# A change to a kernel

A Trainium2 kernel in Tile. Each change is traced through the code before it is run; then its result is given, and at the end why.

## The inputs

From the reference program:

~~~python
D_MODEL = 1024
BATCH = 1
SEQ = 256
DEPTH = 2
HEAD_DIM = 64
CONV_CH = 512
CONV_K = 3
FOX_HEADS = 8
FOX_WIDTH = FOX_HEADS * HEAD_DIM
EVEN_IN = 3 * CONV_CH + 3 * FOX_WIDTH + FOX_HEADS
Q_BLOCK = 128
NSA_GROUPS = 4
NSA_HPG = 4
NSA_HEADS = NSA_GROUPS * NSA_HPG
NSA_WIDTH = NSA_HEADS * HEAD_DIM
NSA_KV = NSA_GROUPS * HEAD_DIM
CMP_LEN = 32
CMP_STRIDE = 16
SLC_LEN = 64
SLC_TOPN = 16
WINDOW = 512
SLC_QCHUNK = 16
ODD_IN = NSA_WIDTH + 6 * NSA_KV + 3 * NSA_HEADS
REL_BUCKETS = 32
REL_MAX_DIST = 128
PEER_HEADS = 8
PEER_NKEYS = 128
PEER_EXPERTS = PEER_NKEYS * PEER_NKEYS
PEER_QDIM = 128
PEER_TOPK = 16
PEER_CHUNK = 128
N_EVEN = (DEPTH + 1) // 2
N_ODD = DEPTH // 2
EPS = 1e-6
NEG_INF = -1e30
FORCE_SCORE = 1e6
SSD_HEADS = 16
SSD_HEAD_DIM = 64
SSD_WIDTH = SSD_HEADS * SSD_HEAD_DIM
SSD_GROUPS = 4
SSD_STATE = 128
CONV_K_2 = 4
SSD_CHUNK = 128
CONV_DIM = SSD_WIDTH + 2 * SSD_GROUPS * SSD_STATE
ATT_HEADS = 16
ATT_HEAD_DIM = 64
ATT_WIDTH = ATT_HEADS * ATT_HEAD_DIM
def setup_inputs(seed=0):
    out = dict(first_inputs(seed))
    for name, value in second_inputs(seed + 1).items():
        if name != "x":
            out[name + "_2"] = value
    return out
def setup_inputs(seed=0):
    import zlib
    import numpy as np
    out = dict(_drawn_inputs(seed))
    spreads = {}
    factors = {'even_q_g': 7.801,
     'even_k_g': 7.219,
     'odd_b_gate': 8.0,
     'odd_q_g': 8.0,
     'odd_k_g': 8.0,
     'odd_cmp_pos': 3.285,
     'ffn1_norm_2': 4.248,
     'd_skip_2': 110.36,
     'ssd_norm_2': 14.15,
     'q_norm_2': 23.1,
     'k_norm_2': 101.307,
     'ffn2_norm_2': 6.113,
     'conv_b_2': 3.493,
     'dt_bias_2': 2.946,
     'a_log_2': 3.393}
    for name, (base, spread) in spreads.items():
        noise = np.random.default_rng([zlib.crc32(name.encode()), seed]).standard_normal(out[name].shape)
        drawn = base * np.exp(spread * noise) if base else spread * noise
        out[name] = jnp.asarray(drawn.astype(out[name].dtype))
    for name, factor in factors.items():
        out[name] = (out[name] * factor).astype(out[name].dtype)
    return out
~~~

## The kernel

This version passes the check below. Parts that the changes do not touch are left out, as marked.

~~~python
from contextlib import ExitStack
from itertools import chain
import numpy as np
import concourse.bacc as bacc
import concourse.bass as bass
import concourse.tile as tile
from concourse import mybir
from concourse.bass_utils import run_bass_kernel_spmd
F32 = mybir.dt.float32
F32R = mybir.dt.float32r
BF = mybir.dt.bfloat16
F16 = mybir.dt.float16
# ... lines 13 to 15 left out
OP = mybir.AluOpType
AX = mybir.AxisListType
PSUM = bass.MemoryType.PSUM
DRAM = bass.MemoryType.DRAM
T = 256
# ... lines 21 to 23 left out
NEG = -1e30
# ... lines 25 to 35 left out
CONST = {}
def _consts():
    at = 0
    for name, n in (("ident", 128), ("esel", 62), ("tval", 2), ("gsel", 7)):
        CONST[name] = (at, n)
        at += n
    return at
N_CONST = _consts()
class Net:
    def __init__(self, tc, io, ctx):
        self.tc, self.nc, self.io = tc, tc.nc, io
        self.keep = ctx.enter_context(tc.tile_pool(name="keep", bufs=1, reuse_waits="tile"))
        self.bufs = {}
        self.buffers(ctx, w_raw=2, w_hi=3, w_lo=3)
        self.nrm = ctx.enter_context(tc.tile_pool(name="norm", bufs=1, reuse_waits="tile"))
        self.first = ExitStack()
        self.dram = ctx.enter_context(tc.tile_pool(name="dram", bufs=1, space=DRAM))
        self.tmp = self.first.enter_context(tc.tile_pool(name="tmp", bufs=1, reuse_waits="tile"))
        self.nlo = 0
        self.pattern = "VVP"
        self.side = "right"
        self.ahead = None
        self.enter = None
        nc = self.nc
        k = self.keep
        self.silc = self.tmp.tile([128, D], F32, name="silc")
        cv = io["cvec"]
        nc.scalar.dma_start(self.silc, bass.AP(tensor=cv.tensor, offset=cv.offset, ap=[[0, 128], [1, D]]))
# ... lines 64 to 70 stand in the diff
        nc.vector.memset(self.eps, EPS)
        self.mods = k.tile([128, 96], F32, name="mods")
        self.mcol = k.tile([128, 32], F32, name="mcol")
        self.ones = k.tile([128, 1], F32, name="ones")
        nc.vector.memset(self.ones, 1.0)
        self.xh = k.tile([128, NB, T], F32R, name="xh")
        self.xl = k.tile([128, NB, T], F32R, name="xl")
        self.ident = self.c("ident")
        self.identr = k.tile([16, 16], F32R, name="identr")
        nc.vector.tensor_copy(self.identr, self.ident[:16, :16])
        self.esel = self.c("esel")
        self.gsel = self.c("gsel")
    def c(self, name):
        a, n = CONST[name]
        return self.cst[:, a:a + n]
    def s(self, name, i=None, n=1, p=128):
        a, w = SMALL[name]
        if i is None:
            return self.sm[:p, a:a + w]
        return self.sm[:p, a + i:a + i + n]
    def other(self):
        return "left" if self.side == "right" else "right"
    def buffers(self, ctx, **more):
        for name, n in more.items():
            pool = ctx.enter_context(self.tc.tile_pool(name=f"{name}{len(self.bufs)}", bufs=n, reuse_waits="tile"))
            self.bufs[name] = self.bufs.get(name, []) + [pool] * n
    def buffer(self, name, shape, dtype):
        pools = self.bufs[name]
# ... lines 99 to 111 left out
    def split(self, src, n=D):
        hi = self.buffer("w_hi", [128, D], F32R)
        lo = self.buffer("w_lo", [128, D], F32R)
        self.nc.scalar.activation(hi[:, :n], src, AF.Copy)
        self.sub(lo[:, :n], src, hi[:, :n].bitcast(F32))
        return hi, lo
    def units(self, ap):
# ... lines 119 to 122 left out
    def prefetch(self, ap):
        u = self.units(ap)
# ... lines 125 to 127 left out
    def stage_units(self, ap):
        u, self.ahead = self.ahead or self.units(ap), None
        return u
    def mm3(self, ps, wh, wl, xh, xl, start, stop):
        mm = self.nc.tensor.matmul
        mm(ps, wh, xh, start=start, stop=False, skip_group_check=True)
        mm(ps, wh, xl, start=False, stop=False, skip_group_check=True)
        mm(ps, wl, xh, start=False, stop=stop, skip_group_check=True)
# ... lines 136 to 143 left out
    def gemm_rows(self, pss, units, x=None):
        xh, xl = x or (self.xh, self.xl)
        for u in range(4):
            hi, lo = next(units)
            for cc in range(2):
                c = 2 * u + cc
                sl = slice(cc * 512, cc * 512 + 512)
                for tt in range(2):
                    ts = slice(tt * 128, tt * 128 + 128)
                    self.mm3r(pss[tt], xh[:, c, ts], xl[:, c, ts], hi[:, sl], lo[:, sl], c == 0, c == NB - 1)
    def mm3r(self, ps, xh, xl, wh, wl, start, stop):
        mm = self.nc.tensor.matmul
        mm(ps, xh, wh, start=start, stop=False, skip_group_check=True)
        mm(ps, xh, wl, start=False, stop=False, skip_group_check=True)
        mm(ps, xl, wh, start=False, stop=stop, skip_group_check=True)
# ... lines 159 to 176 left out
    def norm_start(self, a, ps):
        nc = self.nc
        if a is not None:
            self.sum = self.nrm.tile([128, T], F32, name="sum", bufs=2)
        def square(c):
            sq = self.sum if a is not None and c == 0 else self.nrm.tile([128, T], F32, name="sq", bufs=4)
            nc.scalar.activation(sq, self.x[:, c], AF.Square)
            if a is None:
                nc.tensor.matmul(ps, self.ones.to_broadcast([128, 128]), sq, start=c == 0, stop=c == NB - 1)
                if c == NB - 1:
                    self.r = self.rstd(self.nrm, ps, [128, T], D)
            elif c:
                nc.gpsimd.tensor_tensor(self.sum, self.sum, sq, op=OP.add)
        def block(c):
            if a is None:
                return square(c)
            nc.scalar.activation(self.xh[:, c], self.x[:, c], AF.Copy, scale=a(c))
# ... lines 194 to 199 left out
    def rms(self, ps):
        self.nc.tensor.matmul(ps, self.ones.to_broadcast([128, 128]), self.sum, start=True, stop=True)
        return self.rstd(self.nrm, ps, [128, T], D)
    def norm(self, a, b, blocks=range(NB)):
        nc = self.nc
        for c in blocks:
            t = self.nrm.tile([128, T], F32, name="sq", bufs=4)
# ... lines 207 to 210 left out
    def head_stat(self, tmp, ps, src, b, nb, w, start=None, stop=None):
        sq = self.nrm.tile([128, T], F32, name="sq", bufs=4)
        self.nc.scalar.activation(sq[:, :w], src, AF.Square)
        self.nc.tensor.matmul(ps, self.esel[:, 30 - 2 * b:30 - 2 * b + 2 * nb], sq[:, :w],
# ... lines 215 to 233 left out
    def ada_block(self, u, pool, bufs):
        nc = self.nc
        t = pool.tile([128, D], F32, name="ada", bufs=bufs)
        nc.sync.dma_start(t, self.io["ada"][u])
        nc.vector.scalar_tensor_tensor(t, t, 1.0, self.silc, op0=OP.mult, op1=OP.mult,
                                       accum_out=self.mods[:, u:u + 1])
    def ada(self, n):
        for _ in range(min(n, 96 - self.ada_at)):
            self.ada_block(self.ada_at, self.tmp, 2)
            self.ada_at += 1
# ... lines 244 to 267 left out
    def attend(self, W, ps, mult, vrow, pv, o):
# ... lines 269 to 283 left out
        pt = self.tp.tile([128, 512], F32, name="tp")
# ... lines 285 to 288 left out
        nc.scalar.activation(pts, pt[:, :384], AF.Copy)
        mm = nc.tensor.matmul
        mm(pv[o:o + 64, :], vrow[0], pts[:, 0:256], start=True, stop=False, skip_group_check=True)
        mm(pv[o:o + 64, 128:256], vrow[1], pts[:, 256:384], start=False, stop=True, skip_group_check=True)
    def parts(self, yh, yl, src):
        self.nc.scalar.activation(yh, src, AF.Copy)
        self.nc.vector.tensor_tensor(yl, src, yh.bitcast(F32), op=OP.subtract)
def even_mixer(E):
    nc, tc, io = E.nc, E.tc, E.io
    with ExitStack() as ctx:
        S = ctx.enter_context(tc.tile_pool(name="ev", bufs=1, reuse_waits="tile"))
        W = ctx.enter_context(tc.tile_pool(name="evw", bufs=2, reuse_waits="tile"))
        yh = S.tile([128, NB, T], F32R, name="yh")
        yl = S.tile([128, NB, T], F32R, name="yl")
        qk = S.tile([128, 8, T], F32, name="qk")
        units = E.stage_units(io["even_in"])
        with ExitStack() as ctx2:
            E.pattern = "P"
            A = ctx2.enter_context(tc.tile_pool(name="ada1", bufs=6, reuse_waits="tile"))
            acc = E.accs(ctx2.enter_context(tc.tile_pool(name="acc", bufs=1, space=PSUM, reuse_waits="tile")))
            if E.ada_at == 0:
                for c in range(NB):
                    E.ada_block(NB + c, A, 6)
                    E.ada_block(c, A, 6)
                    E.norm(*E.ada_norm(0, 0, c, 1), [c])
                    E.accum(acc, next(units), E.xh[:, c], E.xl[:, c], c == 0, c == NB - 1)
                E.ada_at = 2 * NB
            for u in range(8):
                nc.scalar.activation(qk[:, u], acc[u // 2][:, u % 2], AF.Copy)
        with ExitStack() as ctx2:
            at = ctx2.enter_context(tc.tile_pool(name="at", bufs=2, space=PSUM, reuse_waits="tile"))
            pvp = ctx2.enter_context(tc.tile_pool(name="pv", bufs=1, space=PSUM, reuse_waits="tile"))
            E.tp = ctx2.enter_context(tc.tile_pool(name="tp", bufs=1, space=PSUM, reuse_waits="tile"))
# ... lines 322 to 343 stand in the diff
            bf = E.s("b_f", 0, p=8)
            z = S.tile([8, T], F32, name="z")
            e = S.tile([8, T], F32, name="e")
            e1 = S.tile([8, T], F32, name="e1")
            l = S.tile([8, T], F32, name="l")
            one = S.tile([8, T], F32, name="one")
            nc.vector.memset(one, 1.0)
            nc.scalar.activation(z, ps[:8], AF.Abs, bias=bf)
            nc.scalar.activation(e, z, AF.Exp, scale=-1.0)
            nc.vector.tensor_scalar(z, ps[:8], bf, 0.0, op0=OP.add, op1=OP.min)
            log1p(E, l, e, e1)
            nc.vector.tensor_tensor(z, l, z, op=OP.subtract)
            cum = S.tile([8, 384], F32, name="cum")
            nc.vector.tensor_tensor_scan(cum[:, 128:], one, z, 0.0, op0=OP.mult, op1=OP.add)
            nc.vector.tensor_copy(cum[:, :128], cum[:, 128:256])
            for u in range(8):
                ps = at.tile([128, T], F32, name="at")
# ... lines 361 to 372 stand in the diff
                for hf in range(2):
                    h, o = 2 * blk + hf, 64 * hf
                    ps = at.tile([128, 384], F32, name="at")
                    m = nc.tensor.matmul
                    m(ps, E.ident[:8, h:h + 1].to_broadcast([8, 128]), cum, start=True, stop=False,
                      skip_group_check=True)
                    m(ps, identb, maskb, start=False, stop=False, skip_group_check=True)
                    m(ps[:, 0:128], qk[o:o + 64, blk, 0:128], qk[o:o + 64, 4 + blk, 0:128], start=False, stop=False,
                      skip_group_check=True)
                    m(ps[:, 128:384], qk[o:o + 64, blk, 128:256], qk[o:o + 64, 4 + blk], start=False, stop=True,
# ... lines 383 to 394 stand in the diff
                    elif k == 1:
                        u = W.tile([128, T], F32, name="u")
                        nc.vector.tensor_tensor(u, ps, cc, op=OP.mult)
                        cv = W.tile([128, T], F32, name="cv")
                        wcol = lambda j: E.s("conv_w", blk * 3 + j)
                        nc.vector.tensor_scalar(cv, u, wcol(2), None, op0=OP.mult)
                        for j in (1, 0):
                            d = 2 - j
                            nc.vector.scalar_tensor_tensor(cv[:, d:], u[:, :T - d], wcol(j), cv[:, d:], op0=OP.mult,
                                                           op1=OP.add)
                    else:
                        nc.vector.tensor_tensor(cv, ps, cv, op=OP.mult)
                        E.parts(yh[:, blk], yl[:, blk], cv)
        with tc.tile_pool(name="acc", bufs=1, space=PSUM, reuse_waits="tile") as ap:
            acc = E.accs(ap)
            units = E.units(io["even_out"])
            for k in range(8):
                E.accum(acc, next(units), yh[:, k], yl[:, k], k == 0, k == 7)
            E.pattern = "VVP"
            E.ada_add(16, 8)
            E.residual(acc, lambda n: E.mods[:, 16 + n:17 + n], ap, "norm_ps")
def log1p(E, out, e, t):
    nc = E.nc
    nc.vector.tensor_scalar(t, e, 1.0, None, op0=OP.add)
    nc.scalar.activation(out, t, AF.Ln)
    nc.vector.scalar_tensor_tensor(e, t, 1.0, e, op0=OP.subtract, op1=OP.subtract)
    nc.vector.reciprocal(t, t)
    nc.vector.tensor_tensor(e, e, t, op=OP.mult)
    nc.vector.tensor_tensor(out, out, e, op=OP.subtract)
def ffn(E, i, half):
    nc, tc, io = E.nc, E.tc, E.io
    with ExitStack() as ctx:
        W = ctx.enter_context(tc.tile_pool(name="ffw", bufs=2, reuse_waits="tile"))
        acc = E.accs(ctx.enter_context(tc.tile_pool(name="acc", bufs=1, space=PSUM, side=E.side, reuse_waits="tile")))
        mm = ctx.enter_context(tc.tile_pool(name="mm", bufs=4, space=PSUM, side=E.other(), reuse_waits="tile"))
        units = E.stage_units(io[f"ffn{half}_{i}"])
        NF = 22
        def drain(k, hh, hl):
            E.accum(acc, next(units), hh, hl, k == 0, k == NF - 1)
# ... lines 434 to 446 left out
        for k in range(NF):
            pg = mm.tile([128, T], F32, name="mm")
            pu = mm.tile([128, T], F32, name="mm")
            if k == 0:
                E.gemms([pg, pu], [next(units), next(units)])
# ... lines 452 to 454 left out
            E.gemm(pg, next(units))
            if k == 1:
                E.gemm(pu, next(units))
# ... lines 458 to 460 left out
            if k > 1:
                E.gemm(pu, next(units))
# ... lines 463 to 467 left out
def peer(E, l):
    nc, tc, io = E.nc, E.tc, E.io
# ... lines 470 to 472 left out
    with ExitStack() as ctx:
        K = ctx.enter_context(tc.tile_pool(name="pk", bufs=1, reuse_waits="tile"))
        mm = ctx.enter_context(tc.tile_pool(name="mm", bufs=2, space=PSUM, reuse_waits="tile"))
        g2 = ctx.enter_context(tc.tile_pool(name="g2", bufs=2, space=PSUM, reuse_waits="tile"))
        acc = E.accs(ctx.enter_context(tc.tile_pool(name="acc", bufs=1, space=PSUM, reuse_waits="tile")))
        ring = K.tile([128, NR * NK, T], F32, name="ring")
        iota = K.tile([128, 128], BF, name="iota")
        ui = E.units(io["peer_u"][l])
        back = iter(())
        def up(k):
            for j in range(NK):
                next(back, None)
                ps = mm.tile([128, T], F32, name="mm")
                E.gemm(ps, next(ui))
                nc.scalar.activation(ring[:, k % NR * NK + j], ps, AF.Gelu_apprx_tanh)
        vi = E.units(io["peer_v"][l])
        V = ctx.enter_context(tc.tile_pool(name="wv", bufs=2, reuse_waits="tile"))
        def down(k, ada=False):
            for j in range(0, NK, 2):
                if ada:
                    E.ada(1)
                wh = V.tile([128, 2, T], F32R, name="wh")
                wl = V.tile([128, 2, T], F32R, name="wl")
                at = k % NR * NK + j
                E.parts(wh, wl, ring[:, at:at + 2])
                for jj in range(2):
                    n = k * NK + j + jj
                    next(back, None)
# ... lines 501 to 509 stand in the diff
            sv = Q.tile([128, 2, 8, 2, 16], F32, name="sv")
            si = Q.tile([128, 2, 8, 2, 16], U32, name="si")
            cv = Q.tile([128, 2, 8, 16], F32, name="cv")
            ci = Q.tile([128, 2, 8, 16], U32, name="ci")
            def top(vals, idx, src, n):
                s2 = W.tile([128, 128], F32, name="s2", bufs=1)[:, :n]
                nc.vector.max(vals[:, 0:8], src)
                nc.vector.max_index(idx[:, 0:8], vals[:, 0:8], src)
                nc.vector.match_replace(s2, vals[:, 0:8], src, -3e38)
                nc.vector.max(vals[:, 8:16], s2)
                nc.vector.max_index(idx[:, 8:16], vals[:, 8:16], s2)
            wq = E.stage_units(io["peer_wq"][l])
            firsts = [mm.tile([128, T], F32, name="mm"), mm.tile([128, T], F32, name="mm"),
                      g2.tile([128, T], F32, name="g2")]
            E.gemms(firsts, [next(wq) for _ in range(3)])
            for h in range(8):
                if h < 3:
                    ps = firsts[h]
                else:
                    ps = mm.tile([128, T], F32, name="mm")
                    E.gemm(ps, next(wq))
                q = E.nrm.tile([128, T], F32, name="sq", bufs=4)
                nc.scalar.activation(q, ps, AF.Copy)
                for p in range(2):
                    sp = g2.tile([128, 2, 128], F32, name="g2")
                    for tt in range(2):
                        nc.tensor.matmul(sp[:, tt], q[p * 64:p * 64 + 64, tt * 128:tt * 128 + 128],
                                         keys[p * 64:p * 64 + 64], start=tt == 0, stop=True, skip_group_check=True)
                    nc.scalar.activation(s[:, :, h, p], sp, AF.Copy)
                for tt in range(2):
                    for p in range(2):
                        top(sv[:, tt, h, p], si[:, tt, h, p], s[:, tt, h, p], 128)
# ... lines 542 to 551 left out
            for tt in range(2):
                for h in range(8):
                    top(cv[:, tt, h], ci[:, tt, h], cand[:, tt * 8 + h], 50)
# ... lines 555 to 561 left out
            c = E.nrm.tile([128, T], F32, name="sq", bufs=4).bitcast(BF)[:, :256]
# ... lines 563 to 579 left out
            for p in range(2):
                for tt in range(2):
                    eq = W.tile([128, 128, 16], BF, name="eq", bufs=1)
                    nc.vector.tensor_tensor(eq, ra[:, p, tt * 128:tt * 128 + 128, None].to_broadcast([128, 128, 16]),
                                            iota[:, None, 0:16].to_broadcast([128, 128, 16]), op=OP.is_equal)
                    eqh = eq.rearrange("p (h k) a -> p h k a", h=8)
                    nc.vector.tensor_tensor(eqh, eqh, sib[:, tt, :, p, None, :].to_broadcast([128, 8, 16, 16]),
# ... lines 587 to 589 left out
                    nc.vector.tensor_tensor(ij[:, p, tt], eq[:, :, 0], eq[:, :, 1], op=OP.add)
            ijt = E.nrm.tile([128, 2, T], BF, name="rs_v256")
            g12 = E.nrm.tile([128, 2, T], F16, name="rs_r256")
# ... lines 593 to 596 left out
            for tt in range(2):
                sl = slice(tt * 128, tt * 128 + 128)
                nc.tensor.transpose(tr[:, 0, sl], ij[:, 0, tt], E.ident)
                nc.tensor.transpose(tr[:, 1, sl], ij[:, 1, tt], E.ident)
                nc.tensor.transpose(tr2[:, 0, sl], exv[:, tt], E.ident)
# ... lines 602 to 610 left out
        def weigh(j0, nj):
            for t0 in range(0, T, 512 // nj):
                nt = min(512 // nj, T - t0)
                sh = [128, nt, nj]
                o = [E.nrm.tile([128, 512], F16, name=n, bufs=b)[:, :nt * nj].rearrange("p (t j) -> p t j", j=nj)
                     for n, b in (("sum", 2), ("sq", 4), ("sq", 4))]
                nc.vector.tensor_tensor(o[0], JT[:, t0:t0 + nt, None].to_broadcast(sh),
                                        iota[:, None, j0:j0 + nj].to_broadcast(sh), op=OP.is_equal)
# ... lines 619 to 630 left out
        for t0 in range(0, T, TB):
            nc.vector.tensor_tensor(OI[:, t0:t0 + TB], IT[:, t0:t0 + TB, None].to_broadcast([128, TB, 128]),
                                    iota[:, None, :].to_broadcast([128, TB, 128]), op=OP.is_equal, saturate=False)
        for _ in weigh(0, 32):
            pass
        up(2)
        E.pattern = "VP"
        up(3)
        up(4)
        back = weigh(32, 48)
        E.pattern = "PPV"
        down(0)
        up(5)
        down(1)
        for _ in back:
            pass
        E.pattern = "VP"
        up(6)
        down(2, True)
        up(7)
        E.pattern = "P"
        back = weigh(80, 48)
        down(3)
        down(4)
        for _ in back:
            pass
        E.pattern = "VP"
        for k in range(5, 8):
            down(k, k < 7)
        E.ada(96)
        E.pattern = "VVP"
        u0 = l * 48 + 40
        E.ada_add(u0, 8)
        E.residual(acc, lambda n: E.mods[:, u0 + n:u0 + n + 1], g2, "g2")
def relative_lines(E, pool):
    nc, io = E.nc, E.io
    mm_ = nc.tensor.matmul
# ... lines 668 to 677 stand in the diff
        nc.vector.tensor_tensor(rest, tab, tb[:, 0], op=OP.subtract)
        nc.vector.tensor_copy(tb[:, 1], rest)
        nc.vector.tensor_tensor(rest, rest, tb[:, 1], op=OP.subtract)
        nc.vector.tensor_copy(tb[:, 2], rest)
        ps = pool.tile([128, 512], F32, name="tp")
        for k in range(3):
            mm_(ps[:16, :384], tb[:, k], oh[:, :384], start=k == 0, stop=k == 2)
        line = B.tile([16, 384], F32, name="line")
        nc.vector.tensor_copy(line, ps[:16, :384])
        E.lines = E.dram.tile([16, 384], F32, name="lines")
        nc.gpsimd.dma_start(E.lines, line)
        ps = pool.tile([128, 2, 16, 16], F32, name="tp")
        for ti in range(2):
            for n in range(16):
                o = 384 + ti * 128 - 16 * n + 240
                for k in range(3):
                    mm_(ps[:, ti, n], oh[:, o:o + 128], tb[:, k], start=ti + n + k == 0, stop=k == 2,
                        skip_group_check=True)
        biasc = B.tile([128, 2, 16, 16], F32, name="biasc")
        nc.vector.tensor_copy(biasc.rearrange("p t h n -> p t n h"), ps)
        E.biasc = E.dram.tile([128, 512], F32, name="biasc_d")
        nc.gpsimd.dma_start(E.biasc, biasc.rearrange("p t h n -> p (t h n)"))
def odd_mixer(E):
    nc, tc, io = E.nc, E.tc, E.io
    mm_ = nc.tensor.matmul
    with ExitStack() as ctx:
        S = ctx.enter_context(tc.tile_pool(name="od", bufs=1, reuse_waits="tile"))
        W = ctx.enter_context(tc.tile_pool(name="odw", bufs=3, reuse_waits="tile"))
# ... lines 706 to 710 left out
        pvp = ctx.enter_context(tc.tile_pool(name="pv", bufs=1, space=PSUM, reuse_waits="tile"))
        tp = ctx.enter_context(tc.tile_pool(name="tp", bufs=1, space=PSUM, reuse_waits="tile"))
# ... lines 713 to 727 left out
        units = E.stage_units(io["odd_in"])
        ctx3 = ctx.enter_context(ExitStack())
        if True:
            mm = ctx3.enter_context(tc.tile_pool(name="mm", bufs=3, space=PSUM, reuse_waits="tile"))
            st = ctx3.enter_context(tc.tile_pool(name="st", bufs=1, space=PSUM, reuse_waits="tile"))
            C = ctx3.enter_context(tc.tile_pool(name="cmp", bufs=1, reuse_waits="tile"))
# ... lines 734 to 738 left out
            firsts = [mm.tile([128, T], F32, name="mm") for _ in range(3)]
            E.gemms(firsts, [next(units) for _ in range(3)])
            k2s = []
            for kv in range(2):
# ... lines 743 to 747 left out
                for u in range(2):
                    if 2 * kv + u < 3:
                        ps = firsts[2 * kv + u]
                    else:
                        ps = mm.tile([128, T], F32, name="mm")
                        E.gemm(ps, next(units))
                    for hf in range(2):
                        src = ps[hf * 64:hf * 64 + 64]
                        nc.scalar.activation(k2[0:64, 2 * u + hf], src, AF.Copy)
                        nc.vector.tensor_copy(k2[64:128, 2 * u + hf, :T - 1], src[:, 1:])
            stat = st.tile([16, 2, T], F32, name="stat")
            for u in range(4):
                ps = mm.tile([128, T], F32, name="mm")
                E.gemm(ps, next(units))
                nc.scalar.activation(kq[:, u], ps, AF.Copy)
# ... lines 763 to 774 left out
            ps = mm.tile([128, T], F32, name="mm")
# ... lines 776 to 780 left out
            ps = tp.tile([128, 2, 48], F32, name="tp")
            for tt in range(2):
                nc.tensor.transpose(ps[:, tt], gt[:, tt * 128:tt * 128 + 128], E.ident[:48, :48])
# ... lines 784 to 788 left out
            ps2 = [mm.tile([128, 512], F32, name="mm") for _ in range(2)]
            E.gemm_rows(ps2, units)
            for tt in range(2):
                nc.scalar.activation(vr[:, tt], ps2[tt], AF.Copy)
            for k in range(8):
                ps = tp.tile([128, 2, T], F32, name="tp")
                mm_(ps, anti, y2[:, 2 * k:2 * k + 2], start=True, stop=True)
                nc.scalar.activation(bias[:, 2 * k:2 * k + 2], ps, AF.Copy)
            kvc = []
            for kv, k2 in enumerate(k2s):
                ps = tp.tile([64, 5, 15], F32, name="tp")
# ... lines 800 to 805 left out
                ps = tp.tile([64, 4, 15], F32, name="tp")
                mm_(ps, w2[:, kv], mid, start=True, stop=True)
                r = C.tile([64, 4, 15], F32, name=f"kvc{kv}")
                nc.scalar.activation(r, ps, AF.Copy)
                kvc.append(r)
            sq = C.tile([64, 4, 15], F32, name="ksq")
            nc.scalar.activation(sq, kvc[0], AF.Square)
            ps = tp.tile([64, 60], F32, name="tp")
            mm_(ps, E.ones[:64].to_broadcast([64, 64]), sq.rearrange("p g n -> p (g n)"), start=True, stop=True)
# ... lines 815 to 822 left out
            ps = tp.tile([128, 4, 64], F32, name="tp")
            for g in range(4):
                nc.tensor.transpose(ps[:, g], vrep[:, g].rearrange("p a b -> p (a b)"), E.ident[:64, :64])
            nc.scalar.activation(vcr, ps, AF.Copy)
        def queries(half):
            stat = st.tile([16, 2, T], F32, name="stat")
            for u in range(4):
                ps = mm.tile([128, T], F32, name="mm")
                E.gemm(ps, next(units))
                nc.scalar.activation(q[:, half * 4 + u], ps, AF.Copy)
                E.head_stat(W, stat[:8, 0], q[:, half * 4 + u], u, 4, T)
            r = E.rows(S, "rq", E.rstd(E.nrm, stat[:8, 0], [8, T], 64, scale=0.125))
# ... lines 835 to 839 left out
        def attend(a):
            pcs = []
            for hf in range(2):
                g, o = 2 * a + hf, 64 * hf
                ps = tp.tile([128, 2, 4, 16], F32, name="tp")
# ... lines 845 to 861 left out
                ps = tp.tile([128, 2, 128], F32, name="tp")
# ... lines 863 to 865 left out
                nc.scalar.activation(pct.rearrange("p (t q) -> p t q", t=2), ps, AF.Copy)
                pcs.append(pct)
            for j in range(4):
                u = a * 4 + j
                pv = pvp.tile([128, T], F32, name="pv")
                for hf in range(2):
# ... lines 872 to 897 left out
                    for br in range(2):
                        pt = tp.tile([128, 384], F32, name="tp")
# ... lines 900 to 903 left out
                        if br == 0:
                            nc.scalar.activation(pts, pt, AF.Copy)
# ... lines 906 to 908 left out
                        mm_(pv[o:o + 64], vr[:, 0, vs], pts[:, :256], start=br == 0, stop=False, skip_group_check=True)
                        mm_(pv[o:o + 64, 128:], vr[:, 1, vs], pts[:, 256:], start=False, stop=False,
                            skip_group_check=True)
                    mm_(pv[o:o + 64], vcr[32 * j:32 * j + 32, g], pcs[hf][32 * j:32 * j + 32], start=False,
                        stop=True, skip_group_check=True)
                E.parts(yh[:, u], yl[:, u], pv)
# ... lines 915 to 918 left out
        acc = E.accs(ctx.enter_context(tc.tile_pool(name="acc", bufs=1, space=PSUM, reuse_waits="tile")))
        attend(1)
        units = E.units(io["odd_out"])
        for k in range(8):
            E.accum(acc, next(units), yh[:, k], yl[:, k], k == 0, k == 7)
        E.ada_add(48 + 16, 8)
        E.residual(acc, lambda n: E.mods[:, 64 + n:65 + n], at, "at")
def second_mixer(E, i):
    nc, tc, io = E.nc, E.tc, E.io
    mm_ = nc.tensor.matmul
    at0 = SMALL["mix_norm"][0] + 8 * i
    with ExitStack() as ctx:
        S = ctx.enter_context(tc.tile_pool(name="sx", bufs=1, reuse_waits="tile"))
        W = ctx.enter_context(tc.tile_pool(name="sxw", bufs=2, reuse_waits="tile"))
        yh = S.tile([128, 16, T], F32R, name="yh")
        yl = S.tile([128, 16, T], F32R, name="yl")
        at = ctx.enter_context(tc.tile_pool(name="at", bufs=2, space=PSUM, side=E.side, reuse_waits="tile"))
        pvp = ctx.enter_context(tc.tile_pool(name="pv", bufs=1, space=PSUM, side=E.side, reuse_waits="tile"))
        E.tp = tp = ctx.enter_context(tc.tile_pool(name="tp", bufs=1, space=PSUM, side=E.side, reuse_waits="tile"))
        ctx2 = ctx.enter_context(ExitStack())
        mm = ctx2.enter_context(tc.tile_pool(name="mm", bufs=3, space=PSUM, side=E.other(), reuse_waits="tile"))
        st = ctx2.enter_context(tc.tile_pool(name="st", bufs=1, space=PSUM, side=E.other(), reuse_waits="tile"))
        scale = lambda c: E.sm[:, at0 + c:at0 + c + 1]
        units = E.stage_units(io[f"mix_{i}_in"])
        qk = S.tile([128, 16, T], F32, name="qk")
        E.load_bsel(S)
        masks = S.tile([128, 512], F32, name="masks")
# ... lines 946 to 952 stand in the diff
        xn = yh[:, :NB], yl[:, :NB]
        stat = st.tile([16, 2, T], F32, name="stat")
        for u in range(0, 16, 2):
            pss = [mm.tile([128, T], F32, name="mm"),
                   pvp.tile([128, T], F32, name="pv") if u == 2 else mm.tile([128, T], F32, name="mm")]
            ws = [next(units) for _ in range(2)]
            if u == 0:
                E.gemms(pss, ws)
                rms = E.rms(tp.tile([128, T], F32, name="tp"))
            for k in range(2):
                if u:
                    E.gemm(pss[k], ws[k])
                nc.vector.tensor_tensor(qk[:, u + k], pss[k], rms, op=OP.mult)
                E.head_stat(W, stat[:, u // 8], qk[:, u + k], (u + k) % 8, 8, T, start=u + k == 0,
                            stop=(u + k) % 8 == 7)
            if u == 2:
                for c in range(NB):
                    t = E.nrm.tile([128, T], F32, name="sq", bufs=4)
                    nc.vector.scalar_tensor_tensor(t, E.x[:, c], scale(c), rms, op0=OP.mult, op1=OP.mult)
                    E.parts(xn[0][:, c], xn[1][:, c], t)
                dw = W.tile([128, 128], F32, name="dw", bufs=1)
                nc.scalar.dma_start(dw, io[f"mix_{i}_dt"])
                ps = at.tile([128, T], F32, name="at")
                E.gemm(ps[:16], E.split(dw, 128), 16, xn)
                dt, acum = (S.tile([16, T], F32, name=n) for n in ("dt", "acum"))
                e, t1, l, one = (t[:, k] for t in (S.tile([16, 2, T], F32, name=n) for n in ("r_hi", "r_lo"))
                                 for k in range(2))
# ... lines 980 to 1004 left out
        for half in range(2):
            pv = [mm.tile([128, 512], F32, name="mm") for _ in range(2)]
            E.gemm_rows(pv, units, xn)
            for tt in range(2):
                nc.scalar.activation(v[:, tt, half * 512:half * 512 + 512], pv[tt], AF.Copy)
        for blk in range(8):
            for u in (blk, 8 + blk):
# ... lines 1012 to 1015 left out
            pv = pvp.tile([128, T], F32, name="pv")
            for hf in range(2):
                h, o = 2 * blk + hf, 64 * hf
                ps = at.tile([128, 384], F32, name="at")
                mm_(ps, identb, maskb, start=True, stop=False, skip_group_check=True)
                mm_(ps[:, 0:128], qk[o:o + 64, blk, 0:128], qk[o:o + 64, 8 + blk, 0:128], start=False, stop=False,
                    skip_group_check=True)
                mm_(ps[:, 128:384], qk[o:o + 64, blk, 128:256], qk[o:o + 64, 8 + blk], start=False, stop=True,
                    skip_group_check=True)
                E.attend(W, ps, mult, [v[:, tt, h * 64:h * 64 + 64] for tt in range(2)], pv, o)
            E.parts(yh[:, 8 + blk], yl[:, 8 + blk], pv)
# ... lines 1027 to 1035 left out
        for u in range(16):
            ps = mm.tile([128, T], F32, name="mm")
            E.gemm(ps, next(units), x=xn)
# ... lines 1039 to 1047 left out
            if u == 7:
                for g in range(4):
                    ps = tp.tile([128, 384], F32, name="tp")
# ... lines 1051 to 1056 left out
                    nc.scalar.activation(cv3[:, 1], ps3[:, 1], AF.Copy, scale=0.25)
                xr = S.tile([128, 2, D], F32, name="bc")
            elif u >= 8 and u % 4 == 3:
                for tt in range(2):
                    ps = tp.tile([128, 512], F32, name="tp")
                    for k in range(4):
                        nc.tensor.transpose(ps[:, k * 128:k * 128 + 128], xs[:, u - 11 + k, tt * 128:tt * 128 + 128],
                                            E.ident)
                    nc.scalar.activation(xr[:, tt, (u - 11) * 128:(u - 7) * 128], ps, AF.Copy, scale=0.5)
        z = S.tile([128, 8, T], F32, name="v")
        for u in range(8):
            ps = mm.tile([128, T], F32, name="mm")
            E.gemm(ps, next(units), x=xn)
# ... lines 1070 to 1072 left out
        stat = tp.tile([16, 2, T], F32, name="tp")
        for blk in range(8):
            g = blk // 2
            pv = pvp.tile([128, T], F32, name="pv")
            for hf in range(2):
                h, o = 2 * blk + hf, 64 * hf
# ... lines 1079 to 1089 left out
                mm_(pv[o:o + 64], xr[:, 0, hs], m[:, :256], start=True, stop=False, skip_group_check=True)
                mm_(pv[o:o + 64, 128:], xr[:, 1, hs], m[:, 256:], start=False, stop=True, skip_group_check=True)
            y = W.tile([128, T], F32, name="y")
            nc.vector.scalar_tensor_tensor(y, xs[:, blk], skip[:, blk:blk + 1], pv, op0=OP.mult, op1=OP.add)
            nc.vector.scalar_tensor_tensor(z[:, blk], y, 0.5, z[:, blk], op0=OP.mult, op1=OP.mult)
            sq = E.nrm.tile([128, T], F32, name="sq", bufs=4)
            nc.scalar.activation(sq, z[:, blk], AF.Square)
            mm_(stat[:4, 0], E.gsel[:, 3 - g:7 - g], sq, start=blk == 0, stop=blk == 7)
        units = E.units(io[f"mix_{i}_out"])
        for k in range(8, 16):
            E.accum(acc, next(units), yh[:, k], yl[:, k], k == 8, False)
        r = E.rows(S, "r", E.rstd(E.nrm, stat[:4, 0], [4, T], 256), lambda t: t[:4, 0], [16, 2, T])
        for blk in range(8):
            g = blk // 2
            if blk % 2 == 0:
# ... lines 1105 to 1107 left out
            nc.vector.scalar_tensor_tensor(y, z[:, blk], E.s("ssd_norm", i * 8 + blk), ps, op0=OP.mult, op1=OP.mult)
            E.parts(yh[:, blk], yl[:, blk], y)
        for blk in range(8):
            E.accum(acc, next(units), yh[:, blk], yl[:, blk], False, blk == 7)
        E.residual(acc, 1.0)
        E.side = E.other()
STAGES = ("ada0", "even", "peer0", "odd", "peer1") + tuple(f"{n}_{i}" for i in range(2) for n in ("ffn1", "mix", "ffn2"))
def build(tc, io, out, stages=STAGES):
    with ExitStack() as ctx:
        E = Net(tc, io, ctx)
# ... lines 1118 to 1120 left out
        if "adaall" in stages:
            E.ada_start()
            E.ada(96)
# ... lines 1124 to 1126 left out
        for i in range(2):
            for h in (1, 2):
                todo[f"ffn{h}_{i}"] = (f"ffn{h}_{i}", (f"ffn{h}_norm", 8 * i), lambda E, i=i, h=h: ffn(E, i, h))
            todo[f"mix_{i}"] = (f"mix_{i}_in", ("mix_norm", 8 * i), lambda E, i=i: second_mixer(E, i))
        def enter(name, pool=None, tile=None):
            ap, scale, _ = todo[name]
# ... lines 1133 to 1139 left out
        with tc.tile_pool(name="norm_ps", bufs=1, space=PSUM) as pool:
# ... lines 1141 to 1143 left out
        for name, nxt in zip(names, names[1:] + [None]):
            if name == "odd" and "lines" in stages:
                with tc.tile_pool(name="tp", bufs=1, space=PSUM, reuse_waits="tile") as tp:
                    relative_lines(E, tp)
# ... lines 1148 to 1166 left out
def buckets(r):
    m = np.maximum(r, 1).astype(np.float32)
    large = 16 + (np.log(m / np.float32(16)) / np.float32(np.log(8.0)) * np.float32(16)).astype(np.int32)
    b = np.where(r < 16, r, np.minimum(large, 31))
    b = np.where(r < 0, 32, b)
    return (np.arange(33)[:, None] == b[None]).astype(np.float32)
def layout(a):
# ... lines 1174 to 1176 left out
    o["xT"] = g["x"][0].reshape(T, NB, 128).transpose(2, 1, 0)
    o["cvec"] = g["c"]
    o["ada"] = g["ada_w"].reshape(2, D, 48, 128).transpose(0, 2, 3, 1).reshape(96, 128, D)
# ... lines 1180 to 1191 left out
    for h in (1, 2):
        for i in range(2):
# ... lines 1194 to 1198 left out
            o[f"ffn{h}_{i}"] = pairs(np.stack(seq + [down[20], down[21]]))
# ... lines 1200 to 1210 left out
    o["rel"] = np.concatenate([g["rel_table"], np.full((1, 16), NEG, f)])
# ... lines 1212 to 1246 left out
    put("a_log", g["a_log_2"].T)
    put("pos", rep(g["odd_cmp_pos"][0].reshape(64, 64)))
    o["small"] = sm
    cst = np.zeros((128, N_CONST), f)
    def putc(name, v):
        at, n = CONST[name]
        cst[:v.shape[0], at:at + n] = v
    p = np.arange(128)
    putc("ident", np.eye(128, dtype=f))
    es = np.zeros((128, 62), f)
    es[p, 30 + p // 64] = 1
    putc("esel", es)
    putc("tval", np.stack([p >= 31, p >= 0], 1).astype(f))
    gs = np.zeros((128, 7), f)
    gs[:, 3] = 1
    putc("gsel", gs)
    o["cst"] = cst
    bs = np.zeros((16, 8, 128), f)
    for h in range(16):
        bs[h, h // 2, (h % 2) * 64:(h % 2) * 64 + 64] = 1
    o["bsel"] = bs.reshape(16, 1024)
    o["iota"] = np.broadcast_to(p.astype(f)[None], (128, 128))
    neg = np.where(p[:, None] >= p[None, :], 0, NEG).astype(f)
    o["causal"] = np.concatenate([neg, 0 * neg, neg], 1)
    o["anti"] = np.eye(128, dtype=f)[::-1]
    s = np.arange(384)
    o["buckets"] = np.concatenate([buckets(255 - s), buckets(np.arange(496) - 271)], 1)
    t, k = np.arange(256)[:, None], np.arange(256)[None]
# ... lines 1275 to 1280 stand in the diff
    nc = bacc.Bacc("TRN2", target_bir_lowering=False, num_devices=1)
    io = {n: nc.dram_tensor(n, a.shape, mybir.dt.from_np(a.dtype), kind="ExternalInput").ap() for n, a in arrays.items()}
    out = nc.dram_tensor("y", (128, NB, T), F32, kind="ExternalOutput").ap()
    with tile.TileContext(nc) as tc:
        build(tc, io, out)
    res = run_bass_kernel_spmd(nc, [arrays], core_ids=[0])
    y = np.asarray(res.results[0]["y"])
    return np.ascontiguousarray(y.transpose(2, 1, 0).reshape(1, T, D))
~~~

## The check

Each version is built for the chip and then run in the instruction-level simulator with its race detector on. The run must end, and the outputs must be finite and agree with the reference within bounds. A version can fail by a data race, a semaphore race, a deadlock, NaN or inf, wrong values, a read of memory that it has not written, or a refusal by the build. The simulator fills memory that was never written with NaN and refuses most reads of bytes that still belong to an earlier tile. Tile gives a tile its slot at its first write; tiles of one tag take their slots in the order in which the code first writes them, while other ready work may be reordered; a deadlock over slots is found when the kernel is built.

## Change 1, to the kernel above

~~~diff
--- before.py
+++ after.py
@@ -64,7 +64,7 @@
         self.cst = k.tile([128, N_CONST], F32, name="cst")
         nc.scalar.dma_start(self.cst, io["cst"])
         self.x = k.tile([128, NB, T], F32, name="x")
-        nc.scalar.dma_start(self.x, io["xT"])
+        nc.sync.dma_start(self.x, io["xT"])
         self.sm = k.tile([128, N_SMALL], F32, name="sm")
         nc.scalar.dma_start(self.sm, io["small"])
         self.eps = k.tile([128, 1], F32, name="eps")
@@ -322,22 +322,24 @@
             mm = ctx2.enter_context(tc.tile_pool(name="mm", bufs=3, space=PSUM, reuse_waits="tile"))
             st = ctx2.enter_context(tc.tile_pool(name="st", bufs=1, space=PSUM, reuse_waits="tile"))
             E.load_bsel(S)
-            masks = S.tile([128, 384], F32, name="masks")
-            nc.scalar.dma_start(masks, io["causal"])
             maskb = S.tile([128, 384], BF, name="maskb")
-            nc.vector.tensor_copy(maskb, masks)
+            nc.gpsimd.dma_start(maskb, io["causal"])
             identb = S.tile([128, 128], BF, name="identb")
             nc.vector.tensor_copy(identb, E.ident)
             fw = S.tile([128, 64], F32, name="fw")
             nc.scalar.dma_start(fw, io["even_f"])
+            v = S.tile([128, 2, 512], F32, name="v")
+            pv = [mm.tile([128, 512], F32, name="mm") for _ in range(2)]
+            E.gemm_rows(pv, units)
             stat = st.tile([16, 2, T], F32, name="stat")
             for u in range(8):
                 E.head_stat(W, stat[:8, u // 4], qk[:, u], u % 4, 4, T, start=u == 0, stop=u % 4 == 3)
+            for tt in range(2):
+                nc.scalar.activation(v[:, tt], pv[tt], AF.Copy)
             E.ada(4)
             r = E.rstd(W, stat[:8], [8, 2, T], 64)
             nc.vector.tensor_scalar(r[:, 0], r[:, 0], 0.125, None, op0=OP.mult)
             r = E.rows(S, "r", r)
-            relative_lines(E, E.tp)
             w = E.split(fw, 64)
             ps = mm.tile([128, T], F32, name="mm")
             E.gemm(ps[:8], w, 8)
@@ -361,12 +363,6 @@
                 E.spread2(ps, r, u // 4, u % 4)
                 nc.vector.scalar_tensor_tensor(qk[:, u], qk[:, u], E.s("e_q_g" if u < 4 else "e_k_g", 0), ps,
                                                op0=OP.mult, op1=OP.mult)
-            v = S.tile([128, 2, 512], F32, name="v")
-            pv = [mm.tile([128, 512], F32, name="mm") for _ in range(2)]
-            E.gemm_rows(pv, units)
-            for tt in range(2):
-                nc.scalar.activation(v[:, tt], pv[tt], AF.Copy)
-            E.ada(4)
             for blk in range(4):
                 E.ada(2)
                 pv = pvp.tile([128, T], F32, name="pv")
@@ -383,12 +379,12 @@
                       skip_group_check=True)
                     E.attend(W, ps, None, [v[:, tt, h * 64:h * 64 + 64] for tt in range(2)], pv, o)
                 E.parts(yh[:, 4 + blk], yl[:, 4 + blk], pv)
+            relative_lines(E, E.tp)
             for blk in range(4):
                 for k in range(3):
                     ps = mm.tile([128, T], F32, name="mm")
                     E.gemm(ps, next(units))
-                    if k and blk < 4:
-                        E.ada(1)
+                    E.ada(1)
                     if k == 0:
                         cc = W.tile([128, T], F32, name="cc")
                         nc.scalar.activation(cc, ps, AF.Copy)
@@ -501,9 +497,7 @@
                     E.accum(acc, next(vi), wh[:, jj], wl[:, jj], n == 0, n == 127)
         E.pattern = "P"
         with tc.tile_pool(name="route", bufs=1, reuse_waits="tile") as Q, tc.tile_pool(name="routew", bufs=2, reuse_waits="tile") as W:
-            iof = E.nrm.tile([128, T], F32, name="sq", bufs=4)[:, :128]
-            nc.scalar.dma_start(iof, io["iota"])
-            nc.vector.tensor_copy(iota, iof)
+            nc.gpsimd.dma_start(iota, io["iota"])
             keys = Q.tile([128, 128], F32, name="keys")
             nc.scalar.dma_start(keys, io["keys"][l])
             s = ring[:, 64:80].rearrange("p (t h) (s k) -> p t h s k", t=2, s=2)
@@ -668,10 +662,8 @@
     with E.tc.tile_pool(name="odb", bufs=1, reuse_waits="tile") as B:
         tab = B.tile([33, 16], F32, name="tab")
         nc.gpsimd.dma_start(tab, io["rel"])
-        ohf = B.tile([33, 880], F32, name="ohf")
-        nc.gpsimd.dma_start(ohf, io["buckets"])
         oh = B.tile([33, 880], BF, name="oh")
-        nc.vector.tensor_copy(oh, ohf)
+        nc.gpsimd.dma_start(oh, io["buckets"])
         tb = B.tile([33, 3, 16], BF, name="tb")
         rest = B.tile([33, 16], F32, name="rest")
         nc.vector.tensor_copy(tb[:, 0], tab)
@@ -946,7 +938,7 @@
         nc.scalar.dma_start(masks, io["dilate"])
         mult, tri = masks[:, :384], masks[:, 384:]
         maskb = S.tile([128, 384], BF, name="maskb")
-        nc.vector.tensor_scalar(maskb, mult, 0.0, NEG, op0=OP.is_equal, op1=OP.mult)
+        nc.gpsimd.dma_start(maskb, io["dilate_mask"])
         identb = S.tile([128, 128], BF, name="identb")
         nc.vector.tensor_copy(identb, E.ident)
         v = S.tile([128, 2, D], F32, name="v")
@@ -1275,6 +1267,7 @@
     d = t - k
     n = ((d >= 0) & (d <= 128)).astype(f) + ((d >= 0) & (d % 4 == 0)) + ((d >= 0) & (d % 16 == 0))
     o["dilate"] = np.concatenate([n[:128, :128], n[128:], (p[:, None] <= p[None])], 1).astype(f)
+    o["dilate_mask"] = np.where(o["dilate"][:, :384] == 0, NEG, 0).astype(f)
     return {k: np.ascontiguousarray(v) for k, v in o.items()}
 def kernel(**inputs):
     arrays = layout(inputs)
~~~

### Trace

1. The hunks, in order.
- `self.x` load: ACT queue to SP queue.
- `even_mixer`: `masks` goes; `maskb` (bf16) is loaded from f32 `io["causal"]` by a GpSimd DMA. `v`, two `mm` PSUM tiles and `gemm_rows` move up before `stat`; the copies into `v` follow the `head_stat` loop. `relative_lines` leaves this place.
- The old `v` block goes, with one `E.ada(4)`.
- `relative_lines(E, E.tp)` is placed after the attention loop; `E.ada(1)` runs for every `k`.
- `peer`: `iof` (tag `sq`) goes; `iota` (bf16) is loaded by GpSimd DMA.
- `relative_lines`: `ohf` goes; `oh` (bf16) is loaded by GpSimd DMA.
- `second_mixer`: `maskb` comes from `io["dilate_mask"]`.
- `layout`: new f32 array `dilate_mask`.

2. `self.x`. Both queues are HWDGE and the dtype is f32 on both sides. Readers such as `activation(sq, self.x[:, c], AF.Square)` read a tile that Tile tracks, so each waits on the DMA's completion. The `sm` load loses no dependency, since it writes another tile. The load stands ahead of the weight loads on SP, which only delays them.

3. Are the four casting DMAs legal? The Trainium skill, "DMA: Bandwidth & Descriptors", states that a DMA whose source and destination dtypes differ must be issued from GpSimd. All four are `nc.gpsimd.dma_start`, all write SBUF. Shapes: `causal` is three [128,128] blocks, [128,384], against `maskb` [128,384]. `iota` is [128,128] on both sides; `ascontiguousarray` makes the broadcast dense. `buckets` is [33, 384+496] = [33,880] against `oh` [33,880]. `dilate_mask` is `o["dilate"][:, :384]`-shaped, [128,384]. The last dim is contiguous in each, so a row is one run; even a split by 2048 elements leaves a row of 880 whole. Descriptor counts stay near the partition count.

4. Do the casts keep the values? 0 and 1 are exact in bf16, as are the integers 0..127 (eight significant bits). NEG = -1e30 lies inside the bf16 exponent range, so it stays finite; a difference of rounding mode moves it by under one percent, and the masked score still exponentiates to 0. In `second_mixer` the old line gave `(mult == 0) * NEG`: NEG where `mult` is 0, else -0.0. The new array is `np.where(dilate[:, :384] == 0, NEG, 0)`, the same columns as `mult = masks[:, :384]`. The sign of zero does not survive the sum in PSUM. `io` is built from `arrays.items()`, so the name `dilate_mask` exists and is f32 by `.astype(f)`.

5. Does the order of `next(units)` change? Before: eight units in the first block, four in `gemm_rows` (`for u in range(4): hi, lo = next(units)`), twelve in the conv loop. Between the old and the new place of `gemm_rows` the printed code uses `w = E.split(fw, 64)` and `E.gemm(ps[:8], w, 8)`, which take `fw`, not a unit, and `spread2`. So units 8..11 still go to `gemm_rows` and 12..23 to the conv loop. `E.xh`, `E.xl` are complete after the `c` loop of the first block, which precedes both places.

6. Slots of tag `mm`, three buffers, sized by [128,512] f32 = 2048 bytes, one bank each. New order of first writes: `pv[0]`, `pv[1]`, then `ps` for the forget gate, then the twelve conv tiles. `pv[0]` and `pv[1]` are released by `activation(v[:, tt], pv[tt], AF.Copy)`. Those copies stand on ACT after eight `Square` activations. The squares need `sq` slots (four), freed by the `head_stat` matmuls into `stat`, a different bank; those need only `qk` and `esel`. `gemm_rows` needs splits on ACT and Pool and `w_hi`/`w_lo` slots (three each), freed by its own matmuls unit by unit. None of these needs the copies, so no cycle forms. The gate `ps` takes the third slot without waiting; its readers `z` Abs and `tensor_scalar(z, ps[:8], ...)` release it. In the old order three tiles were also live at most. Banks: at 2, pv 1, tp 1, mm 3, st 1, total 8, unchanged.

7. Do accumulation groups now collide? `gemm_rows` opens `pv[0]` and `pv[1]` with `c == 0` and closes them at `c == 7`, each in its own bank. `stat` opens with `start=u == 0` in the `st` bank. The Trainium skill, "PSUM — Partial Sum Buffer", states that a first matmul clears bits in its own bank only, so interleaving leaves both groups intact. `v` is fully written, `tt` = 0 and 1, before `E.attend` reads `v[:, tt, h*64:h*64+64]`, at most columns 448..511.

8. Weight buffer tags. `E.split(fw, 64)` used to take a `w_hi`/`w_lo` slot before units 8..11; it now takes one after them. The bodies of `buffer` and `units` are left out, so whether `units` holds tiles ahead is not visible. In either order the `fw` split sits between two consecutive units of the same iterator (7 and 8 before, 11 and 12 now). Any unit fetched ahead plus the `fw` pair is freed in order: `E.gemm(ps[:8], w, 8)` follows the split at once and needs only the free `mm` slot of step 6.

9. The `ada` count. `ada_at` is 16 after the first block. Before: 4 + 4 + 4×2 + 4×2 = 24, ending at 40. After: 4 + 4×2 + 4×3 = 24, ending at 40. The blocks are written in the same index order. Which are read inside the stage? `E.ada_add(16, 8)` and `E.mods[:, 16+n]` at the end need 16..23. New order: `ada(4)` writes 16..19, `blk` 0 writes 20, 21, `blk` 1 writes 22, 23, long before. Columns 24..39 serve `peer` 0 and are all written by the last conv trip (`blk` 3, `k` 2 writes 39), before `residual`. No printed line between the two places reads `mods`.

10. `relative_lines` moved. It takes tiles named `tp` from `E.tp` (one buffer): [128,512] and [128,2,16,16] f32, 2048 bytes each. The eight `attend` tiles now come first, each released by `activation(pts, pt[:, :384], AF.Copy)`; then the first `ps` is released by `tensor_copy(line, ...)` and the second by the `biasc` copy. Each release needs nothing from a later tile. `E.lines` and `E.biasc` are DRAM tiles; the even attention passes `None` and uses `cum`, `maskb`, `qk`. Their readers are in left-out lines of the odd stage, which runs after the call in both orders.

11. SBUF. Pool `ev` loses `masks`, 1536 bytes per partition. Pool `odb` loses `ohf`, 3520 bytes. `odb` opens later, when more tags of `ev` and `evw` exist, but these pools live across the whole stage in both versions and their tags are otherwise unchanged. The net is a shrink.

12. Removed blocks and Pool neighbours. With `iof` goes one tile of the four-buffer tag `sq`, and the waits that it brought. `iota` readers (`is_equal` against `iota[:, None, ...]`) now depend on the DMA. With `masks` and `ohf` go only their own copy waits. In `second_mixer` `masks` is still loaded for `mult` and `tri`. The new DMAs share the Pool queue with `sub` and `tensor_tensor(self.sum, ...)`; the slots they wait for are held by earlier work, which does not need later Pool work.

13. Weighing. No fault was followed to a failure. The riskiest new access is the early write of `pv[0]`, `pv[1]` in tag `mm`, closed by `nc.scalar.activation(v[:, tt], pv[tt], AF.Copy)` before the third tile is needed. Next is the casting load of `maskb`, legal on GpSimd. The remaining doubt lies in the left-out weight buffer code. The version should pass.

Verdict before the run: it passes the check (chance of passing: 85 in 100).

### Result

The version passed the check.

## Why change 1 passed

A near version read memory that it had not written, or went out of bounds:

~~~text
RuntimeError: Attempt to read data for sbuf tensor mods_85 (id: 11) accessed memory that's partially uninitialized
~~~

From that version to this one:

~~~diff
--- before.py
+++ after.py
@@ -385,6 +385,5 @@
                     ps = mm.tile([128, T], F32, name="mm")
                     E.gemm(ps, next(units))
-                    if k and blk < 4:
-                        E.ada(1)
+                    E.ada(1)
                     if k == 0:
                         cc = W.tile([128, T], F32, name="cc")
~~~

The change deletes one `E.ada(4)` from `even_mixer` and must win those four blocks back before the stage ends. `ada_block` is the printed writer of `mods`, one column per call, through `accum_out=self.mods[:, u:u + 1]`, and `ada` walks `ada_at` upward by one. The first block leaves `E.ada_at = 2 * NB`, 16. The old kernel added 4 + 4 + 4×2 + 4×2 = 24 and ended at 40. This version adds 4 + 4×2 + 4×3 = 24 and also ends at 40, because `E.ada(1)` now runs for all three `k` of each `blk`.

The near version kept `if k and blk < 4:`, so the conv loop gave 4×2 = 8 and the stage ended at 36. Columns 36..39 of `mods` were unwritten at that point, which matches "mods_85 ... partially uninitialized". The message names no reader. The printed reads at the end of the stage (`E.ada_add(16, 8)`, `E.mods[:, 16 + n:17 + n]`) cover 16..23 and are written in both versions, so the reader is likely the setup of the norm for `peer` 0, in left-out lines, traced before the next `E.ada` call.

The rule comes from the code and the two runs: by the end of this stage `ada_at` must be past every column of `mods` that is read before the next call to `ada`; 40 is, 36 is not. On a chip such a read would use stale SBUF bytes as modulation values (not run).

The trace in hindsight. Step 9 decided it: both counts are 24, ending at 40, with column 39 written at `blk` 3, `k` 2. The near run shows that 36 was too few; the last step ranked the `mm` slots riskier and did not name this count.

Resting on left-out lines: step 8 (`buffer`, `units`), step 9's claim that 24..39 serve `peer` 0, step 10 (readers of `E.lines`, `E.biasc`, release inside `attend`), and step 11, whose pool-lifetime argument formed no total. The pass settles the weight buffer doubt and the space in the build and simulator; the rounding of the casting DMAs on a chip is not run.

To carry over. When a change moves or deletes calls that advance a shared cursor filling a table column by column (here `E.ada(n)` into `mods`), add up the calls with real trip counts and check that the cursor ends the stage at the same value as before.
